# Attention value weighting: high and low value parts packed into one stationary operand, two accumulators per head pair, and a join step before the output split

A Trainium2 kernel in Tile, reviewed for correctness before it was run.

## The reference

~~~python
import math
import jax, jax.numpy as jnp
from jax import lax
import numpy as np
D_MODEL = 1024
BATCH = 1
SEQ = 512
DEPTH = 2
N_A = DEPTH // 2
N_B = DEPTH - N_A
CONV_W = 3
HEAD_DIM = 64
N_HEADS = D_MODEL // HEAD_DIM
N_KV_HEADS = 4
GROUP = N_HEADS // N_KV_HEADS
WINDOW = 128
BLOCK = 128
ROT_DIM = HEAD_DIM // 4
ROPE_THETA = 500000.0
D_FF = ((8 * D_MODEL // 3 + 255) // 256) * 256
EPS = 1e-6
NEG = -1e30
kernel_name = "yoco_shortconv_swa_sink_hybrid"
def rmsnorm(x, g):
    xf = x.astype(jnp.float32)
    r = lax.rsqrt(jnp.mean(xf * xf, axis=-1, keepdims=True) + EPS)
    return (xf * r).astype(x.dtype) * g
def rope_tables(seq_len, dtype):
    inv_freq = ROPE_THETA ** (-jnp.arange(0, ROT_DIM, 2, dtype=jnp.float32) / ROT_DIM)
    ang = jnp.arange(seq_len, dtype=jnp.float32)[:, None] * inv_freq[None, :]
    return jnp.cos(ang)[:, None, :].astype(dtype), jnp.sin(ang)[:, None, :].astype(dtype)
def partial_rotary(t, cos, sin):
    half = ROT_DIM // 2
    t1, t2, rest = t[..., :half], t[..., half:ROT_DIM], t[..., ROT_DIM:]
    return jnp.concatenate([t1 * cos - t2 * sin, t2 * cos + t1 * sin, rest], axis=-1)
def causal_depthwise_conv3(u, w):
    s = u.shape[1]
    up = jnp.pad(u, ((0, 0), (CONV_W - 1, 0), (0, 0)))
    return up[:, 0:s] * w[0] + up[:, 1:s + 1] * w[1] + up[:, 2:s + 2] * w[2]
def short_conv_mixer(h, w_in, conv_w, w_out):
    bcx = h @ w_in
    b_gate, c_gate, u = jnp.split(bcx, 3, axis=-1)
    y = b_gate * causal_depthwise_conv3(c_gate * u, conv_w)
    return y @ w_out
def swiglu(h, w_gate_up, w_down):
    g, u = jnp.split(h @ w_gate_up, 2, axis=-1)
    return (jax.nn.silu(g) * u) @ w_down
def sliding_window_sink_attention(q, k, v, sinks):
    bsz, s = q.shape[0], q.shape[1]
    nb = s // BLOCK
    qb = q.reshape(bsz, nb, BLOCK, N_KV_HEADS, GROUP, HEAD_DIM)
    def with_prev(t):
        tb = t.reshape(bsz, nb, BLOCK, N_KV_HEADS, HEAD_DIM)
        prev = jnp.concatenate([jnp.zeros_like(tb[:, :1]), tb[:, :-1]], axis=1)
        return jnp.concatenate([prev, tb], axis=2)
    kk, vv = with_prev(k), with_prev(v)
    scale = 1.0 / math.sqrt(HEAD_DIM)
    scores = jnp.einsum('bnqhgd,bnkhd->bnhgqk', qb, kk).astype(jnp.float32) * scale
    qi = jnp.arange(BLOCK)[:, None]
    kj = jnp.arange(2 * BLOCK)[None, :]
    diff = BLOCK + qi - kj
    band = (diff >= 0) & (diff < WINDOW)
    not_pad = (jnp.arange(nb)[:, None, None] > 0) | (kj[None] >= BLOCK)
    valid = band[None] & not_pad
    scores = jnp.where(valid[None, :, None, None], scores, NEG)
    sink = jnp.broadcast_to(
        sinks.astype(jnp.float32).reshape(N_KV_HEADS, GROUP)[None, None, :, :, None, None],
        scores.shape[:-1] + (1,))
    probs = jax.nn.softmax(jnp.concatenate([scores, sink], axis=-1), axis=-1)[..., :-1]
    out = jnp.einsum('bnhgqk,bnkhd->bnqhgd', probs.astype(v.dtype), vv)
    return out.reshape(bsz, s, N_HEADS * HEAD_DIM)
def setup_inputs(seed: int = 0) -> dict:
    key = jax.random.key(seed)
    ks = jax.random.split(key, 24)
    f32 = jnp.float32
    D, F = D_MODEL, D_FF
    QD = N_HEADS * HEAD_DIM
    KVD = N_KV_HEADS * HEAD_DIM
    def nrm(k, shape, fan_in):
        return jax.random.normal(k, shape, f32) * (fan_in ** -0.5)
    def gain(k, shape):
        return 1.0 + 0.05 * jax.random.normal(k, shape, f32)
    return {
        "x": jax.random.normal(ks[0], (BATCH, SEQ, D), f32),
        "a_pre_norm": gain(ks[1], (N_A, D)),
        "a_w_in": nrm(ks[2], (N_A, D, 3 * D), D),
        "a_conv_w": nrm(ks[3], (N_A, CONV_W, D), CONV_W),
        "a_w_out": nrm(ks[4], (N_A, D, D), D),
        "a_post_norm": gain(ks[5], (N_A, D)),
        "ffn_pre_norm": gain(ks[6], (DEPTH, D)),
        "ffn_w_gate_up": nrm(ks[7], (DEPTH, D, 2 * F), D),
        "ffn_w_down": nrm(ks[8], (DEPTH, F, D), F),
        "ffn_post_norm": gain(ks[9], (DEPTH, D)),
        "kv_norm": gain(ks[10], (D,)),
        "w_kv": nrm(ks[11], (D, 2 * KVD), D),
        "b_pre_norm": gain(ks[12], (N_B, D)),
        "b_w_q": nrm(ks[13], (N_B, D, QD), D),
        "b_sinks": 0.5 * jax.random.normal(ks[14], (N_B, N_HEADS), f32),
        "b_w_o": nrm(ks[15], (N_B, QD, D), QD),
        "b_post_norm": gain(ks[16], (N_B, D)),
    }
def reference(x, a_pre_norm, a_w_in, a_conv_w, a_w_out, a_post_norm,
              ffn_pre_norm, ffn_w_gate_up, ffn_w_down, ffn_post_norm,
              kv_norm, w_kv,
              b_pre_norm, b_w_q, b_sinks, b_w_o, b_post_norm):
    bsz, s, _ = x.shape
    cos, sin = rope_tables(s, x.dtype)
    h = x
    for l in range(DEPTH):
        if l < N_A:
            mix = short_conv_mixer(rmsnorm(h, a_pre_norm[l]), a_w_in[l], a_conv_w[l], a_w_out[l])
            h = h + rmsnorm(mix, a_post_norm[l])
        else:
            j = l - N_A
            if j == 0:
                kv = rmsnorm(h, kv_norm) @ w_kv
                k_sh, v_sh = jnp.split(kv, 2, axis=-1)
                k_sh = partial_rotary(k_sh.reshape(bsz, s, N_KV_HEADS, HEAD_DIM), cos, sin)
                v_sh = v_sh.reshape(bsz, s, N_KV_HEADS, HEAD_DIM)
            q = (rmsnorm(h, b_pre_norm[j]) @ b_w_q[j]).reshape(bsz, s, N_HEADS, HEAD_DIM)
            q = partial_rotary(q, cos, sin)
            attn = sliding_window_sink_attention(q, k_sh, v_sh, b_sinks[j]) @ b_w_o[j]
            h = h + rmsnorm(attn, b_post_norm[j])
        ff = swiglu(rmsnorm(h, ffn_pre_norm[l]), ffn_w_gate_up[l], ffn_w_down[l])
        h = h + rmsnorm(ff, ffn_post_norm[l])
    return h
_drawn_inputs = setup_inputs
def setup_inputs(seed=0):
    import zlib
    import numpy as np
    out = dict(_drawn_inputs(seed))
    spreads = {}
    factors = {'b_sinks': 5.944}
    for name, (base, spread) in spreads.items():
        noise = np.random.default_rng([zlib.crc32(name.encode()), seed]).standard_normal(out[name].shape)
        drawn = base * np.exp(spread * noise) if base else spread * noise
        out[name] = __import__('jax').numpy.asarray(drawn.astype(out[name].dtype))
    for name, factor in factors.items():
        out[name] = (out[name] * factor).astype(out[name].dtype)
    return out
~~~

## The kernel before

This version passed the check below.

Parts that the change does not touch are left out, as marked.

~~~python
from contextlib import ExitStack
import numpy as np
import concourse.bass as bass
import concourse.tile as tile
from concourse import mybir
from concourse._compat import with_exitstack
from concourse.masks import make_identity
F32 = mybir.dt.float32
F32R = mybir.dt.float32r
AF = mybir.ActivationFunctionType
ALU = mybir.AluOpType
PSUM = bass.MemoryType.PSUM
P = 128
D = 1024
S = 512
KT = D // P
F = 2816
NF = F // P
ROUNDS = [(0, 6), (6, 10), (10, 14), (14, 18), (18, 22)]
PLAIN = 2
ADDED = (1, 2, 3, 4, 5, 7)
BEGIN = {
    "c0": "g00", "c1": "g01", "c3": "g02", "c4": "d00", "c6": "g03", "o0": "g04", "o1": "d01",
    "0f1": "g05", "0p0": "g06", "0p1": "d02", "0p2": "g07", "0p3": "g08", "0s1": "g09", "0p6": "d03",
    "a0": "g10", "a1": "g11", "a3": "g12", "a4": "d10", "a6": "g13", "a7": "g14", "a8": "d11",
    "1f0": "g15", "1f1": "g16", "1p0": "d12", "1p2": "g17", "1p3": "g18", "1s1": "g19", "1p6": "d13",
}
CONV = (
    "c2 u2 b2 c3 u3 b3 c4 u4 b4 c5 u5 P1 P5 b5 P6 P3 c6 P7 P2 u6 P4 b6 w0 c7 u7 w1 b7 w2 w3"
)
LAST = (9, 6, 4, 2)
WARM = 9
LEAD = 2
LINE_LEAD = 3
EARLY_IN, REST_IN = 2, 0
ORDER = (
    "R- S0 T0 T1 O- Q0 M0 Q1 Z0 P0 P1 S1 T2 T3 L0 Q2 L1 G M1 E00 E01 k H- g0 Q3 P2 P3 E10 E11 Z1 z0 W0 L2 L3 A A A N0 W1 W2 N1 W3 g1 z1"
)
NEXT = (0, 1, 2, 3, 4, 6, 7)
STEP = {
    "S": "scores", "M": "maxima", "E": "exponents", "N": "normalise", "T": "turn", "P": "high",
    "L": "low", "W": "weigh", "O": "out", "Q": "project", "R": "rotate", "H": "split",
    "G": "weights", "Z": "project", "z": "out",
}
N_SLOT, N_WIDE, N_RAW, N_W = 35, 18, 7, 4
BOTH = 4
EARLY = 4
HD = 64
NH = 16
NKV = 4
NB = 4
EPS = 1e-6
G_APRE, G_KV, G_BPRE = 0, 8, 16
G_FPRE = (24, 32)
G_CONV = 40
N_GAIN = 64
B_CONV, B_ATT, B_FFN = 0, 1, (2, 3)
@with_exitstack
def yoco_kernel(
    ctx: ExitStack,
    tc: tile.TileContext,
    xT: bass.AP,
    x: bass.AP,
    gains: bass.AP,
    behind: bass.AP,
    sinks: bass.AP,
    tables: bass.AP,
    w_in: bass.AP,
    w_ob: bass.AP,
    w_out: bass.AP,
    w_gu: bass.AP,
    w_gb: bass.AP,
    w_dn: bass.AP,
    w_k: bass.AP,
    w_v: bass.AP,
    w_q: bass.AP,
    w_o: bass.AP,
    out: bass.AP,
):
    nc = tc.nc
    E = mybir.EngineType
    ALL = {E.PE, E.DVE, E.Activation, E.Pool}
    const = ctx.enter_context(tc.tile_pool(name="const", bufs=1))
    big = ctx.enter_context(tc.tile_pool(name="big", bufs=N_SLOT))
    wides = ctx.enter_context(tc.tile_pool(name="wides", bufs=N_WIDE))
    wraw = ctx.enter_context(tc.tile_pool(name="wraw", bufs=N_RAW))
    wsp = ctx.enter_context(tc.tile_pool(name="wsp", bufs=N_W))
    small = ctx.enter_context(tc.tile_pool(name="small", bufs=3))
    hbm = ctx.enter_context(tc.tile_pool(name="hbm", bufs=1, space=bass.MemoryType.DRAM))
    ps_mm = ctx.enter_context(tc.tile_pool(name="ps_mm", bufs=4, space=PSUM))
    ps_sc = ctx.enter_context(tc.tile_pool(name="ps_sc", bufs=2, space=PSUM))
    ps_pt = ctx.enter_context(tc.tile_pool(name="ps_pt", bufs=2, space=PSUM))
# ... lines 93 to 96 left out
    def slot(s, dt=F32, w=S):
        return big.tile([P, w], dt, tag="slot", name=name(s), padded_shape=[P, S])
    def wide(s, dt=F32):
        return wides.tile([P, D], dt, tag="wide", name=name(s))
    def halves(s, dt=F32):
        w = wide(s, dt)
        return w[:, :S], w[:, S:]
    turn = [0]
    def bank(s, pool=None):
        if pool is None:
            pool = (ps_mm, ps_sc, ps_mm, ps_pt)[turn[0] % 4]
            turn[0] += 1
        return pool.tile([P, S], F32, tag="bank", name=name(s))
    gt = const.tile([P, N_GAIN], F32, name="gt")
    ident = const.tile([P, P], F32, name="ident")
    make_identity(nc, ident)
    ones = const.tile([P, P], F32, name="ones")
    nc.vector.memset(ones, 1.0)
    ones_r = const.tile([P, P], F32R, name="ones_r")
    nc.vector.memset(ones_r.bitcast(F32), 1.0)
    mhalf = const.tile([P, 4], F32, name="mhalf")
    nc.vector.memset(mhalf, -0.5)
    mask = const.tile([P, 2 * P], F32, name="mask")
    snk = const.tile([P, NH], F32, name="snk")
    nsnk = const.tile([P, NH], F32, name="nsnk")
    hs = [None] * NB
    kept = [hbm.tile([P, D], F32, name=f"kept{t}") for t in range(NB)]
    def g(col, k):
        return gt[:, col + k : col + k + 1]
    def fetch(src, n=D):
        raw = wraw.tile([P, D], F32, tag="raw", name=name("raw"))
        dst = raw[:, :n]
        if len(src.shape) == 3:
            src, dst = src.rearrange("k p c -> p k c"), dst.rearrange("p (k c) -> p k c", c=S)
        nc.sync.dma_start(dst, src)
        return raw
    class Two:
        def __init__(self, s, dt):
            self.of = [slot(s, dt) for _ in range(2)]
        def __getitem__(self, at):
            h = at[1].start // S
            return self.of[h][:, at[1].start - h * S : at[1].stop - h * S]
    def split_weights(src, raw=None, slots=False):
        if raw is None:
            raw = fetch(src)
        if slots:
            hi, lo = Two("whi", F32R), Two("wlo", F32R)
            for h in range(2):
                c = slice(h * S, (h + 1) * S)
                nc.scalar.activation(hi[:, c], raw[:, c], AF.Copy)
                nc.vector.tensor_tensor(out=lo[:, c], in0=raw[:, c], in1=hi[:, c].bitcast(F32),
                                        op=ALU.subtract)
            return hi, lo
        hi = wsp.tile([P, D], F32R, tag="whi", name=name("whi"))
        lo = wsp.tile([P, D], F32R, tag="wlo", name=name("wlo"))
        nc.scalar.activation(hi, raw, AF.Copy)
        nc.vector.tensor_tensor(out=lo, in0=raw, in1=hi.bitcast(F32), op=ALU.subtract)
        return hi, lo
    def mm3(out, whi, wlo, xhi, xlo, start, stop, **kw):
        nc.tensor.matmul(out, whi, xlo, start=start, stop=False, **kw)
        nc.tensor.matmul(out, whi, xhi, start=False, stop=False, **kw)
        nc.tensor.matmul(out, wlo, xhi, start=False, stop=stop, **kw)
    def project(ps, w, x, c0=0, c1=S):
        whi, wlo = w
        for k in range(KT):
            kk = slice(k * P, (k + 1) * P)
            mm3(ps[:, c0:c1], whi[:, kk], wlo[:, kk], x[k][0][:, c0:c1], x[k][1][:, c0:c1],
                k == 0, k == KT - 1)
    def unit(ps, t, ws, x, ks, n, k0=0, c0=0, c1=S):
        tk = slice(t * P, (t + 1) * P)
        for k in ks:
            w = ws[k // 2]
            kk = slice((k % 2) * S + c0, (k % 2) * S + c1)
            mm3(ps, x[k0 + k][0][:, tk], x[k0 + k][1][:, tk], w[0][:, kk], w[1][:, kk],
                k == 0, k == n - 1)
    xt = [halves("xt") for _ in range(KT // 2)]
    xt = [xt[k // 2][k % 2] for k in range(KT)]
    first = [wraw.tile([P, D], F32, tag="raw", name=name("raw")) for _ in range(3)]
# ... lines 175 to 193 left out
    class Update:
        def __init__(self, mix, gain, gpres):
            self.mix, self.gpres, self.gain = mix, gpres, gain
            self.s, self.v, self.r = (
                small.tile([P, n], F32, tag=tag, name=name(tag))
# ... lines 199 to 207 left out
        def take(self, t, half, ps):
            m = self.mix[t][:, half * S : (half + 1) * S]
            nc.vector.tensor_tensor(out=m, in0=ps, in1=m, op=ALU.add)
        def square_mix(self, t, half):
            m = self.mix[t][:, half * S : (half + 1) * S]
# ... lines 213 to 215 left out
        def take_quarter(self, t, c, ps):
            m = self.mix[t][:, S + c : S + c + 256]
            i = 2 * t
            if c:
                nc.vector.tensor_scalar(out=self.s[:, i : i + 1], in0=self.s[:, i : i + 1],
                                        scalar1=self.s[:, 8:9], scalar2=EPS, op0=ALU.add,
                                        op1=ALU.add)
            nc.vector.tensor_tensor(out=m, in0=ps[:, :256], in1=m, op=ALU.add)
            if not c:
                nc.scalar.activation(self.junk[:, S : S + 256], m, AF.Square, scale=1 / 32,
                                     accum_out=self.s[:, 8:9])
                return
            nc.vector.tensor_tensor_reduce(out=self.junk[:, S : S + 256], in0=m, in1=m,
                                           scale=1 / D, scalar=self.s[:, i : i + 1],
                                           op0=ALU.mult, op1=ALU.add,
                                           accum_out=self.v[:, t : t + 1])
            nc.gpsimd.tensor_tensor(out=self.r[:, t : t + 1], in0=self.v[:, t : t + 1],
                                    in1=mhalf[:, :1], op=ALU.pow)
        def scale(self, t, half):
            c = slice(half * S, (half + 1) * S)
            m = self.mix[t][:, c]
            nc.vector.tensor_tensor(out=m, in0=m, in1=self.G[:, c], op=ALU.mult)
        def mean(self, t):
            nc.vector.tensor_scalar(
                out=self.v[:, t : t + 1], in0=self.s[:, 2 * t : 2 * t + 1],
                scalar1=self.s[:, 2 * t + 1 : 2 * t + 2], scalar2=EPS, op0=ALU.add, op1=ALU.add,
            )
            nc.gpsimd.tensor_tensor(out=self.r[:, t : t + 1], in0=self.v[:, t : t + 1],
                                    in1=mhalf[:, :1], op=ALU.pow)
        def update(self, t, c0=0, c1=D):
            c = slice(c0, c1)
            nc.vector.scalar_tensor_tensor(
                out=hs[t][:, c], in0=self.mix[t][:, c], scalar=self.r[:, t : t + 1],
                in1=hs[t][:, c], op0=ALU.mult, op1=ALU.add,
            )
            if self.leaves:
# ... lines 252 to 255 left out
        def mean2(self, t):
            i = 4 + t
            nc.vector.tensor_scalar(
                out=self.v[:, i : i + 1], in0=self.s[:, 8 + t : 9 + t], scalar1=EPS,
                scalar2=None, op0=ALU.add,
            )
            nc.gpsimd.tensor_tensor(out=self.r[:, i : i + 1], in0=self.v[:, i : i + 1],
                                    in1=mhalf[:, :1], op=ALU.pow)
        def norm(self, t):
            self.xn[t] = wide("xn")
            nc.scalar.activation(self.xn[t], hs[t], AF.Copy, scale=self.r[:, 4 + t : 5 + t])
        def turn(self, b, ts):
            hf = ts[0] // 2
            if (b, hf) not in self.banks:
                self.banks[b, hf] = bank("xt", (ps_pt, ps_sc)[b % 2])
            ps = self.banks[b, hf]
            for f in (b, b + 4):
                for t in ts:
                    c = (f // 4) * 256 + (t % 2) * P
                    nc.tensor.transpose(ps[:, c : c + P], self.xn[t][:, f * P : (f + 1) * P],
                                        ident)
        def split(self, n, f, hf):
            if self.x[n][f] is None and n == 0 and f < BOTH:
                two = wide("xhl", F32R)
# ... lines 280 to 328 left out
    class Ahead:
# ... lines 330 to 339 left out
        def hi(self):
            raw = self.raws.pop(0)
            hi = wsp.tile([P, D], F32R, tag="whi", name=name("whi"))
            lo = wsp.tile([P, D], F32R, tag="wlo", name=name("wlo"))
# ... lines 344 to 353 left out
    class Raw:
# ... lines 355 to 358 left out
        def fetch(self):
            self.tile, c = wraw.tile([P, D], F32, tag="raw", name=name("raw")), 0
# ... lines 361 to 367 left out
    class Job:
        alone = slots = False
        begun = None
        def __init__(self, raws, run, then=None, make=None):
            self.raws, self.run, self.then, self.make = raws, run, then, make
        def add(self):
            if self.make:
                raw = self.raws[0].tile
                nc.vector.tensor_tensor(out=raw, in0=raw, in1=self.raws[1].tile, op=ALU.add)
        def prepare(self):
# ... lines 378 to 384 left out
            hi = wsp.tile([P, D], F32R, tag="whi", name=name("whi"))
            lo = wsp.tile([P, D], F32R, tag="wlo", name=name("wlo"))
# ... lines 387 to 389 left out
            self.w = hi, lo
    def in_line(jobs, late, paced=True):
        raws = []
        for j, job in enumerate(jobs):
# ... lines 394 to 419 left out
    class Sums:
        def __init__(self, blocks, shape, every=True):
            self.blocks = blocks
            n = 4 if every else 2
            self.sums = [hbm.tile(shape, F32, name=name("hsum")) for _ in range(n)]
# ... lines 425 to 434 left out
    def issue(n, behind=None):
        for dst, src, op in issues[:n]:
# ... lines 437 to 443 left out
            if behind is not None:
                tc.add_manual_dep(
# ... lines 446 to 466 left out
    def pair_sums(gr, to):
# ... lines 468 to 476 left out
        def first():
            nc.scalar.activation(h, a11, AF.Copy)
            nc.vector.tensor_tensor(out=lo, in0=a11, in1=h.bitcast(F32), op=ALU.subtract)
        def add(p, q, u, v, w):
            nc.vector.tensor_tensor(out=p, in0=u, in1=v, op=ALU.subtract)
            nc.vector.scalar_tensor_tensor(out=q, in0=p if w is a11 else s2, scalar=-1.0,
                                           in1=w, op0=ALU.mult, op1=ALU.subtract)
        def split(src):
            hi, lo = slot("ahi", F32R), slot("alo", F32R)
            nc.scalar.activation(hi, src, AF.Copy)
# ... lines 487 to 531 left out
    cols = small.tile([P, 4], F32, tag="cols", name=name("cols"))
    ws = [[wsp.tile([P, D], F32R, tag=tag, name=name(tag)) for tag in ("whi", "wlo")]
# ... lines 534 to 536 left out
    sums = small.tile([P, 4], F32, tag="sums", name=name("sums"))
# ... lines 538 to 541 left out
    with tc.manual_schedule(engines=ALL):
        warm = small.tile([P, 1], F32, tag="warm", name=name("warm"))
# ... lines 544 to 559 left out
        FIRST = {0: [(0, 0, P), (0, P, 384)], 1: [(0, 384, 768)], 2: [(0, 768, D), (1, 0, S)],
# ... lines 561 to 588 left out
        v = small.tile([P, 4], F32, tag="v", name=name("v"))
# ... lines 590 to 606 left out
    res.leaves = True
    def conv(f, pc=None, pu=None, pb=None):
        eng = nc.gpsimd if f < KT - 1 else nc.vector
        cr, ur = halves("cru")
        cu, t = halves("cut")
        br, y = halves("bry")
        if f < KT // 2:
            if f % 2 == 0:
                both.append(wide("yy"))
            y = both[-1][:, f % 2 * S : (f % 2 + 1) * S]
        def first(pc):
            nc.vector.tensor_tensor(out=cr, in0=pc, in1=rows, op=ALU.mult)
        def second(pu):
# ... lines 620 to 629 left out
        def third(pb):
            nc.vector.tensor_tensor(out=br, in0=pb, in1=rows, op=ALU.mult)
            eng.tensor_tensor(out=y, in0=t, in1=br, op=ALU.mult)
        def split():
            hi, lo = slot("yhi", F32R), slot("ylo", F32R)
            nc.scalar.activation(hi, y, AF.Copy)
# ... lines 636 to 675 left out
    with tc.manual_schedule(engines=ALL):
# ... lines 677 to 702 left out
        ws = [line[f"w{n}"].w for n in range(4)]
    def tile_done(res, t, square=True):
        if t > 0:
            res.mean2(t - 1)
# ... lines 707 to 809 left out
    def ffn(l, before, ahead, gain, gpres, following):
# ... lines 811 to 825 left out
        def gate_jobs(q, factors, out, to, then):
# ... lines 827 to 844 left out
            def take(p):
                x, y, z = (banks.get(c) for c in "XYZ")
                st, u, gr = kept
                g0, g1 = (gr.rearrange("p (e h c) -> p e h c", e=2, h=2)[:, :, h]
                          for h in range(2))
                def add(out, a, b):
                    nc.vector.tensor_tensor(out=out, in0=a, in1=b, op=ALU.add)
                if p == 2:
# ... lines 853 to 941 left out
        with tc.manual_schedule(engines=ALL):
# ... lines 943 to 946 left out
            def then(hf, k):
                if hf == 0 and k in (5, 6):
                    for b in ((0, 1), (2, 3))[k - 5]:
                        before.turn(b, (2,))
                if hf == 0 and k == 6:
                    for b in range(4):
                        before.turn(b, (3,))
                    for f in range(KT):
                        before.split(0, f, 1)
                    for b in range(4):
                        before.keep(b, 1)
                if hf == 1 and k == 1:
                    factors.update(before.factors())
                if hf == 1 and k == 3:
                    sum_on(f"{l}f0")
            factors = {}
# ... lines 963 to 967 left out
            jobs, behind_one = [], []
            for rd, (f0, f1) in enumerate(ROUNDS):
                last = rd == len(ROUNDS) - 1
                for f in range(max(f0, PLAIN), f1, 2):
                    q = (f - PLAIN) // 2
                    jobs += gate_jobs(q, factors, pair_acts if last else pair_sums, acts[rd],
                                      lambda q=q: sum_on(f"{l}p{q}"))
                    if behind_one and not (last and f < f1 - 2):
                        jobs += behind_one.pop()
                if last:
# ... lines 978 to 986 left out
            for at, job in zip(LAST, closing):
                job.slots = True
                jobs.insert(len(jobs) - at, job)
            in_line(jobs, late)
            if l == 1:
                nc.gpsimd.drain()
        res = Update(mix, gain, gpres)
        res.load()
# ... lines 995 to 998 left out
        if gpres:
            ahead = Ahead(following)
            with tc.manual_schedule(engines=ALL):
                close(ws, acts[-1], 0, res, ahead, sooner=True)
            return res, ahead
        with tc.manual_schedule(engines=ALL):
            for t in range(NB):
                for half in range(2):
                    if (t, half) == (NB - 1, 1):
                        for c in (0, 256):
                            ps = bank("pmix")
                            unit(ps[:, :256], t, ws[2:], acts[-1], range(n), n, 0, c, c + 256)
                            res.take_quarter(t, c, ps)
# ... lines 1012 to 1014 left out
                    else:
                        ps = bank("pmix")
                        unit(ps, t, ws[2 * half :], acts[-1], range(n), n)
                        res.take(t, half, ps)
# ... lines 1019 to 1034 left out
    wk, wv = ahead.ready[:2], ahead.ready[2:4]
    pk = [bank("pk", ps_mm) for _ in range(2)]
    pv2 = [bank("pv", ps_mm) for _ in range(2)]
    pv = [pv2[j // 2][:, (j % 2) * 256 : (j % 2 + 1) * 256] for j in range(NB)]
    def values(j, k):
        w = wv[k // 4]
        kk = slice((k % 4) * 256, (k % 4 + 1) * 256)
        tk = slice(j * P, (j + 1) * P)
        mm3(pv[j], xkv[k][0][:, tk], xkv[k][1][:, tk], w[0][:, kk], w[1][:, kk],
            k == 0 and j % 2 == 0, k == KT - 1 and j % 2 == 1, skip_group_check=True)
    swap = [(i + 8) % 16 if i < 16 else i for i in range(32)]
    ctab, stab = slot("ctab"), slot("stab")
    for i, t in enumerate((ctab, stab)):
        nc.sync.dma_start(t, tables[:, i * S : (i + 1) * S])
    def rope_begin(ps):
        sh = slot("sh")
        nc.vector.stream_shuffle(sh, ps, swap)
        a = slot("ra")
        nc.vector.tensor_tensor(out=a, in0=ps, in1=ctab, op=ALU.mult)
        return sh, a
    def rope_turn(sh, eng):
        eng.tensor_tensor(out=sh, in0=sh, in1=stab, op=ALU.mult)
    def rope_add(sh, a, eng):
        eng.tensor_tensor(out=a, in0=a, in1=sh, op=ALU.add)
        return a
    def rope(ps, eng):
# ... lines 1061 to 1063 left out
    def rope_split(a, eng, large=False):
        hi, lo = halves("rhl", F32R) if large else (slot("rhi", F32R), slot("rlo", F32R))
        nc.scalar.activation(hi, a, AF.Copy)
        eng.tensor_tensor(out=lo, in0=a, in1=hi.bitcast(F32), op=ALU.subtract)
        return hi, lo
    class Queries:
# ... lines 1070 to 1072 left out
        def weights(self):
            self.w = split_weights(w_q[self.t])
        def project(self, part):
            if part == 0:
                self.ps = bank("pq", ps_pt if self.t < 2 else ps_mm)
            whi, wlo = self.w
            for k in (2 * part, 2 * part + 1):
                kk = slice(k * P, (k + 1) * P)
                mm3(self.ps, whi[:, kk], wlo[:, kk], *xq[k], k == 0, k == KT - 1)
        def rotate(self, eng=nc.gpsimd):
            self.rot = rope(self.ps, eng)
        def split(self, eng=nc.gpsimd):
            self.hi, self.lo = rope_split(self.rot, eng, True)
    class Heads:
        def __init__(self, t):
            self.t = t
            self.pss, self.pe, self.nm, self.sums, self.turned = {}, {}, {}, {}, {}
        def spans(self, half):
            return [(i, slice(i * 256, i * 256 + (P if half == i == 0 else 256)))
                    for i in range(2)]
        def scores(self, half):
            khi, klo = ks[self.t // 4]
            qhi, qlo = qs[self.t].hi, qs[self.t].lo
            pool = ps_mm if half and self.t in NEXT else ps_sc
            self.pss[half] = pss = [bank("psc", pool) for _ in range(2)]
            for i, cc in self.spans(half):
                n = 2 * half + i
                q = slice(n * P, (n + 1) * P)
                kk = slice(max(n - 1, 0) * P, max(n + 1, 2) * P)
                cc = slice(i * 256, (i + 1) * 256)
                rows = [slice(e * HD, (e + 1) * HD) for e in range(2)]
                for i, (x, y) in enumerate(((qhi, klo), (qhi, khi), (qlo, khi))):
                    for e, r in enumerate(rows):
                        nc.tensor.matmul(pss[e][:, cc], x[r, q], y[r, kk], start=i == 0,
                                         stop=i == 2)
        def maxima(self, half):
            pss = self.pss[half]
            nm = small.tile([P, 2, 2], F32, tag="nm", name=name("nm"))
            pe = [slot("s") for _ in range(2)]
            self.pe[half], self.nm[half] = pe, nm
            for i, cc in self.spans(half):
                for e in range(2):
                    h = 2 * self.t + e
                    nc.vector.tensor_tensor_reduce(
                        out=pe[e][:, cc], in0=pss[e][:, cc],
                        in1=mask[:, 256 - (cc.stop - cc.start) :],
                        scale=-0.125, scalar=nsnk[:, h : h + 1], op0=ALU.add, op1=ALU.min,
                        accum_out=nm[:, e, i : i + 1],
                    )
        def exponents(self, half, i):
            pe, nm = self.pe[half], self.nm[half]
            if i == 0:
                se = small.tile([P, 2, 2], F32, tag="se", name=name("se"))
                rs = small.tile([P, 2, 2], F32, tag="rs", name=name("rs"))
# ... lines 1127 to 1130 left out
                nc.scalar.activation(
                    pe[e][:, cc], pe[e][:, cc], AF.Exp, bias=nm[:, e, i : i + 1],
                    scale=-1.0, accum_out=rs[:, e, i : i + 1],
                )
            if i == 1:
                for e in range(2):
                    h = 2 * self.t + e
                    nc.scalar.activation(se[:, e], nm[:, e], AF.Exp, bias=snk[:, h : h + 1])
        def normalise(self, half):
            se, rs = self.sums[half]
            pe = self.pe[half]
            nc.vector.tensor_tensor(out=se, in0=se, in1=rs, op=ALU.add)
            rd = small.tile([P, 2, 2], F32, tag="rd", name=name("rd"))
            nc.vector.reciprocal(out=rd, in_=se)
            for i, cc in self.spans(half):
                for e in range(2):
                    nc.vector.tensor_scalar(
                        out=pe[e][:, cc], in0=pe[e][:, cc], scalar1=rd[:, e, i : i + 1],
                        scalar2=None, op0=ALU.mult,
                    )
        def turn(self, j):
            pt = bank("pt", ps_pt)
            nq = 2 if j < NB - 1 else 1
            for e in range(2):
                for typ in range(nq):
                    n = j + typ
                    c = (n % 2) * 256 + (P if typ == 0 and n > 0 else 0)
                    nc.tensor.transpose(
                        pt[:, (e * nq + typ) * P : (e * nq + typ + 1) * P],
                        self.pe[n // 2][e][:, c : c + P], ident,
                    )
            if nq == 2:
                phi, plo = slot("phi", F32R), slot("plo", F32R)
                self.turned[j] = phi, plo, pt, phi, plo
            else:
                view = [p.rearrange("p (e c) -> p e c", e=2)[:, :, P:] for p in last_p]
                self.turned[j] = *last_p, pt[:, :256].rearrange("p (e c) -> p e c", e=2), *view
        def high(self, j):
            _, _, pt, phi, plo = self.turned[j]
            nc.scalar.activation(phi, pt, AF.Copy)
        def low(self, j):
            _, _, pt, phi, plo = self.turned[j]
            nc.vector.tensor_tensor(out=plo, in0=pt, in1=phi.bitcast(F32), op=ALU.subtract)
        def weigh(self, j):
            if j == 0:
                self.po = bank("po", ps_mm)
            hk = 2 * (self.t // 4)
            phi, plo = self.turned[j][:2]
            q = min(j, NB - 2) * P
            for e in range(2):
                vc = slice((2 * hk + e) * HD, (2 * hk + 2 + e) * HD)
                pc = slice(e * 256, (e + 1) * 256)
                mm3(self.po[:, q : q + 256], vt[j][0][:, vc], vt[j][1][:, vc],
                    phi[:, pc], plo[:, pc], j == 0 and e == 0, j == NB - 1 and e == 1,
                    skip_group_check=True)
        def out(self):
            if self.t < BOTH:
                hi, lo = halves("ohl", F32R)
            else:
                hi, lo = slot("ohi", F32R), slot("olo", F32R)
            nc.scalar.activation(hi, self.po, AF.Copy)
            nc.vector.tensor_tensor(out=lo, in0=self.po, in1=hi.bitcast(F32), op=ALU.subtract)
            at.append((hi, lo))
    class Early:
        def __init__(self, u):
            self.half, self.t = u // NB, u % NB
        def project(self):
            self.ps = bank("pe", ps_mm)
            unit(self.ps, self.t, early_w[2 * self.half :], at, range(EARLY), EARLY)
        def out(self):
            if self.half == 0:
                mix_o[self.t] = wide("mixo")
            nc.scalar.activation(mix_o[self.t][:, self.half * S : (self.half + 1) * S], self.ps,
                                 AF.Copy)
    mix_o = [None] * NB
    early_w, rest_w = [], []
    qs = [Queries(t) for t in range(KT)]
    hp = [Heads(t) for t in range(KT)]
    early = [Early(u) for u in range(2 * NB)]
    at = []
    with tc.manual_schedule(engines=ALL):
        def splits(*ns):
            for n, f in ns:
                res.split(n, f, 0)
        def turn_on(b):
            res.turn(b, (2, 3))
            res.split(0, b, 1)
        res.mean(3)
        res.scale(3, 0)
        res.scale(3, 1)
        res.update(3)
        res.mean2(2)
        splits((0, 4), (0, 5), (1, 2), (1, 3))
        res.square(3)
        res.norm(2)
        res.mean2(3)
        splits((0, 6), (0, 7), (1, 0), (1, 1))
        res.norm(3)
        splits(*((1, f) for f in range(4, KT)))
        for hf in range(2):
            c = slice(hf * 256, (hf + 1) * 256)
            for k in range(KT):
                kk = slice(k * P, (k + 1) * P)
                for ps, (whi, wlo) in zip(pk, wk):
                    mm3(ps[:, c], whi[:, kk], wlo[:, kk], xkv[k][0][:, c], xkv[k][1][:, c],
                        k == 0, k == KT - 1)
                if hf == 0 and k == KT - 1:
                    turn_on(0)
                values(2 * hf, k)
                values(2 * hf + 1, k)
                if hf == 0 and k == KT - 1:
                    for b in range(1, 4):
                        turn_on(b)
            if hf == 0:
                for f in range(4, KT):
                    res.split(0, f, 1)
            if hf == 0:
                for f in range(KT):
                    res.split(1, f, 1)
                ahead.one()
        vt = [halves("vt", F32R) for _ in range(NB)]
        for pair in vt:
            for v in pair:
                nc.gpsimd.memset(v.bitcast(F32), 0.0)
        last_p = [slot("lp", F32R) for i in range(2)]
        for p in last_p:
            nc.gpsimd.memset(p.bitcast(F32), 0.0)
        qs[0].w = ahead.ready[4]
        for part in range(4):
            qs[0].project(part)
        ahead.hi()
        rot = rope(pk[0], nc.vector)
        ahead.lo()
        qs[1].w = ahead.ready[5]
        ks = [rope_split(rot, nc.vector)]
        begun_k = rope_begin(pk[1])
        qs[LEAD].weights()
        nc.scalar.activation(warm, ones[:, 0:1], AF.Exp)
        for part in range(4):
            qs[1].project(part)
        qs[0].rotate(nc.vector)
        dst = [[v.rearrange("p (h d) -> p h d", d=2 * HD)[:, :, :HD] for v in pair]
               for pair in vt]
        src = [p.rearrange("p (h d) -> p h d", d=HD) for p in pv]
        for j in range(NB):
            nc.scalar.activation(dst[j][0], src[j], AF.Copy)
        for j in range(NB):
            if j == 2:
                qs[0].split(nc.vector)
            nc.vector.tensor_tensor(out=dst[j][1], in0=src[j], in1=dst[j][0].bitcast(F32),
                                    op=ALU.subtract)
    with tc.manual_schedule(engines=ALL):
        sum_on("a0")
        for i in range(KT + 2):
            if i == KT:
                res = Update(mix_o, B_ATT, [G_FPRE[1]])
                res.leaves = True
                ahead = Ahead(first_weights(1))
            if i == KT + 1:
                res.load()
            order = ORDER
            if i in NEXT:
                order = order.replace("S1 ", "").replace("S0 ", "S0 S1 ")
            for c in order.split():
                if c == "A":
                    if i == KT:
                        ahead.one()
                    continue
                if c == "k":
                    if i == 3:
                        ks.append(rope_split(rot_k, nc.gpsimd))
                    continue
                late = c.endswith("-")
                op, n = c[0], [int(d) for d in c[1:].rstrip("-")]
                t = i - late
                if op == "g":
                    u = 2 * (t - EARLY - 1) + n[0]
                    if u in (-2, -1, 2, 3):
                        j = u + 2 if u < 0 else u
                        early_w.append(split_weights(w_o[j // 2, j % 2], slots=j >= EARLY_IN))
                    continue
                if op in "SMENTPLWO":
                    t -= op in "TPLWO"
                    of = hp
                elif op in "QRH":
                    t += LEAD
                    of = qs
                elif op == "G":
                    t += LEAD + 1
                    of = qs
                    if KT <= t < KT + 4:
                        j = t - KT
                        rest_w.append(split_weights(w_o[j // 2, 2 + j % 2], slots=j >= REST_IN))
                else:
                    t = 2 * (t - EARLY - 1) + n.pop(0)
                    of = early
                if 0 <= t < len(of) and not (op in "RH" and t < LEAD - 1):
                    getattr(of[t], STEP[op])(*n)
                if op == "H" and i == 1:
                    rope_turn(begun_k[0], nc.gpsimd)
                if op == "H" and i == 2:
                    rot_k = rope_add(*begun_k, nc.gpsimd)
                if op in "RH" and i <= KT:
                    issue(len(issues) // 2 if op == "R" else len(issues))
            if i <= KT:
                sum_on(f"a{i + 1}")
        close(rest_w, at, EARLY, res, ahead, lambda: sum_on(f"a{KT + 2}"), 1)
    ffn(1, res, ahead, B_FFN[1], [], [])
def _lay_out(x, a_pre_norm, a_w_in, a_conv_w, a_w_out, a_post_norm, ffn_pre_norm,
             ffn_w_gate_up, ffn_w_down, ffn_post_norm, kv_norm, w_kv, b_pre_norm, b_w_q,
             b_sinks, b_w_o, b_post_norm):
    c = np.ascontiguousarray
    def cols(v):
        return np.asarray(v).reshape(KT, P).T
    def stationary(w, n):
        w = np.asarray(w)
        k = w.shape[0] // P
        return w.reshape(k, P, n, P).transpose(2, 1, 0, 3).reshape(n, P, k * P)
    heads = np.arange(NH).reshape(NKV // 2, 2, NH // NKV).transpose(0, 2, 1).ravel()
    wq = np.asarray(b_w_q[0]).reshape(D, NH, HD)[:, heads].reshape(D, NH * HD)
    wo = np.asarray(b_w_o[0]).reshape(NH, HD, D)[heads].reshape(NH * HD, D)
    def moving(w):
        w = np.asarray(w)
        return w.reshape(-1, 2, P, 2, S).transpose(3, 0, 2, 1, 4).reshape(2, -1, P, 2 * S)
    def blocks(w):
        w = np.asarray(w).reshape(-1, 2, P, 2, S).transpose(1, 3, 0, 2, 4)
        return np.stack([w[0, 0], w[0, 1], w[1, 1], w[1, 0]])
    gains = np.concatenate(
# ... lines 1359 to 1366 left out
    tables[:, :S] = 1.0
    for b in (0, HD):
        tables[b : b + half, :S] = np.cos(ang)
        tables[b + half : b + 2 * half, :S] = np.cos(ang)
# ... lines 1371 to 1402 left out
def kernel(**inputs):
# ... lines 1404 to 1407 left out
    for n, a in _lay_out(**inputs).items():
        arrays[f"in_{n}_dram"] = a
        args.append(nc.dram_tensor(f"in_{n}_dram", a.shape, mybir.dt.from_np(a.dtype),
                                   kind="ExternalInput").ap())
    args.append(nc.dram_tensor("out_0_dram", (NB, P, D), F32, kind="ExternalOutput").ap())
# ... lines 1413 to 1417 left out
~~~

## The change

The change cuts the probability-times-value product from three matmuls to two per head and key block. The zero padding beside each head's values is replaced by the low part, so one 128-column stationary operand yields the high product on 64 partitions and the low product on the other 64. Each head of a pair accumulates in its own PSUM bank. A new `join` step moves the low half across and adds the two, and `out` then splits the sum as before, from SBUF. The packed values take one 512-column slot per key block instead of a padded wide pair, and the zeroing is dropped.

~~~diff
--- before.py
+++ after.py
@@ -33,14 +33,14 @@
 LEAD = 2
 LINE_LEAD = 3
 EARLY_IN, REST_IN = 2, 0
 ORDER = (
-    "R- S0 T0 T1 O- Q0 M0 Q1 Z0 P0 P1 S1 T2 T3 L0 Q2 L1 G M1 E00 E01 k H- g0 Q3 P2 P3 E10 E11 Z1 z0 W0 L2 L3 A A A N0 W1 W2 N1 W3 g1 z1"
+    "R- S0 T0 T1 O- Q0 M0 Q1 o- Z0 P0 P1 S1 T2 T3 L0 Q2 L1 G M1 E00 E01 k H- g0 Q3 P2 P3 E10 E11 Z1 z0 W0 L2 L3 A A A N0 W1 W2 N1 W3 g1 z1"
 )
 NEXT = (0, 1, 2, 3, 4, 6, 7)
 STEP = {
     "S": "scores", "M": "maxima", "E": "exponents", "N": "normalise", "T": "turn", "P": "high",
-    "L": "low", "W": "weigh", "O": "out", "Q": "project", "R": "rotate", "H": "split",
+    "L": "low", "W": "weigh", "O": "join", "o": "out", "Q": "project", "R": "rotate", "H": "split",
     "G": "weights", "Z": "project", "z": "out",
 }
 N_SLOT, N_WIDE, N_RAW, N_W = 35, 18, 7, 4
 BOTH = 4
@@ -1172,25 +1172,32 @@
             _, _, pt, phi, plo = self.turned[j]
             nc.vector.tensor_tensor(out=plo, in0=pt, in1=phi.bitcast(F32), op=ALU.subtract)
         def weigh(self, j):
             if j == 0:
-                self.po = bank("po", ps_mm)
+                self.po = [bank("po", ps_mm) for _ in range(2)]
             hk = 2 * (self.t // 4)
-            phi, plo = self.turned[j][:2]
             q = min(j, NB - 2) * P
+            for i, p in enumerate(self.turned[j][:2]):
+                for e in range(2):
+                    nc.tensor.matmul(self.po[e][:, q : q + 256],
+                                     vt[j][:, (hk + e) * P : (hk + e + 1) * P],
+                                     p[:, e * 256 : (e + 1) * 256], start=i == j == 0,
+                                     stop=i == 1 and j == NB - 1, skip_group_check=True)
+        def join(self):
+            self.o = slot("o")
+            rows = [slice(e * HD, (e + 1) * HD) for e in range(2)]
             for e in range(2):
-                vc = slice((2 * hk + e) * HD, (2 * hk + 2 + e) * HD)
-                pc = slice(e * 256, (e + 1) * 256)
-                mm3(self.po[:, q : q + 256], vt[j][0][:, vc], vt[j][1][:, vc],
-                    phi[:, pc], plo[:, pc], j == 0 and e == 0, j == NB - 1 and e == 1,
-                    skip_group_check=True)
+                nc.scalar.activation(self.o[rows[e]], self.po[e][rows[1 - e]], AF.Copy)
+            for e in range(2):
+                nc.vector.tensor_tensor(out=self.o[rows[e]], in0=self.po[e][rows[e]],
+                                        in1=self.o[rows[e]], op=ALU.add)
         def out(self):
             if self.t < BOTH:
                 hi, lo = halves("ohl", F32R)
             else:
                 hi, lo = slot("ohi", F32R), slot("olo", F32R)
-            nc.scalar.activation(hi, self.po, AF.Copy)
-            nc.vector.tensor_tensor(out=lo, in0=self.po, in1=hi.bitcast(F32), op=ALU.subtract)
+            nc.scalar.activation(hi, self.o, AF.Copy)
+            nc.vector.tensor_tensor(out=lo, in0=self.o, in1=hi.bitcast(F32), op=ALU.subtract)
             at.append((hi, lo))
     class Early:
         def __init__(self, u):
             self.half, self.t = u // NB, u % NB
@@ -1247,12 +1254,9 @@
             if hf == 0:
                 for f in range(KT):
                     res.split(1, f, 1)
                 ahead.one()
-        vt = [halves("vt", F32R) for _ in range(NB)]
-        for pair in vt:
-            for v in pair:
-                nc.gpsimd.memset(v.bitcast(F32), 0.0)
+        vt = [slot("vt", F32R) for _ in range(NB)]
         last_p = [slot("lp", F32R) for i in range(2)]
         for p in last_p:
             nc.gpsimd.memset(p.bitcast(F32), 0.0)
         qs[0].w = ahead.ready[4]
@@ -1268,18 +1272,17 @@
         nc.scalar.activation(warm, ones[:, 0:1], AF.Exp)
         for part in range(4):
             qs[1].project(part)
         qs[0].rotate(nc.vector)
-        dst = [[v.rearrange("p (h d) -> p h d", d=2 * HD)[:, :, :HD] for v in pair]
-               for pair in vt]
-        src = [p.rearrange("p (h d) -> p h d", d=HD) for p in pv]
+        dst = [v.rearrange("p (g a d) -> p g a d", g=2, d=HD) for v in vt]
+        src = [p.rearrange("p (g e d) -> p g e d", g=2, d=HD) for p in pv]
         for j in range(NB):
-            nc.scalar.activation(dst[j][0], src[j], AF.Copy)
+            nc.scalar.activation(dst[j][:, :, 0::3], src[j], AF.Copy)
         for j in range(NB):
             if j == 2:
                 qs[0].split(nc.vector)
-            nc.vector.tensor_tensor(out=dst[j][1], in0=src[j], in1=dst[j][0].bitcast(F32),
-                                    op=ALU.subtract)
+            nc.vector.tensor_tensor(out=dst[j][:, :, 1:3], in0=src[j],
+                                    in1=dst[j][:, :, 0::3].bitcast(F32), op=ALU.subtract)
     with tc.manual_schedule(engines=ALL):
         sum_on("a0")
         for i in range(KT + 2):
             if i == KT:
@@ -1308,10 +1311,10 @@
                     if u in (-2, -1, 2, 3):
                         j = u + 2 if u < 0 else u
                         early_w.append(split_weights(w_o[j // 2, j % 2], slots=j >= EARLY_IN))
                     continue
-                if op in "SMENTPLWO":
-                    t -= op in "TPLWO"
+                if op in "SMENTPLWOo":
+                    t -= op in "TPLWOo"
                     of = hp
                 elif op in "QRH":
                     t += LEAD
                     of = qs
~~~

## The check

The check is the build for the chip, then a run in the instruction-level simulator with its race detector on. The run must end, and the outputs must be finite and agree with the reference within bounds. The ways it can end:

A. it passes
B. a data race: two accesses to the same memory (SBUF, PSUM or DRAM) that nothing orders, a PSUM bank conflict among them
C. a semaphore race: a wait that different increments can meet, or an increment or clear that is not ordered with a wait and can change what the wait sees
D. deadlock or hang: instructions wait on each other for ever, whether the build finds the cycle, the simulator stops, or the run times out
E. NaN or inf turns up in an output or on the way
F. wrong values: finite, but they differ from the reference by more than the check allows
G. a read of memory that was never written or still holds another tile's data, or an access out of bounds
H. the build refuses the kernel: no space, an operand or instruction that the hardware rules do not allow, or a check of the builder such as low-precision accumulation
I. the chip stops the program with an error

## The review, before the run

**Layout (safe).** `dst` views a value tile as `(g a d)`, with `a` = hi0, lo0, lo1, hi1.
- `0::3` writes a = 0 and 3; `1:3` writes a = 1 and 2. All 512 columns are written, so the removed memset leaves no hole.
- Columns `(hk + e) * P` with `hk` 0 or 2 select `[hi0|lo0]` or `[lo1|hi1]` of the right group.
- `join` copies `po[e][rows[1 - e]]` (the low product) into `rows[e]` and adds `po[e][rows[e]]`. The sum is right and includes lo×lo.
- The ScalarE copy shifts 64 partitions, at quadrant-aligned starts. The VectorE add has one PSUM input and equal start partitions.

**PSUM flags (safe).** `start=i == j == 0` is true once per bank. The Trainium skill's PSUM page says this clears the bits of the whole bank, so columns first reached at j = 1 or 2 are overwritten and later ones add. The two groups lie in different banks.

**Step table (safe).** `o-` and `O-` both reach t = i-2, after `W3` of the previous trip. `join` precedes `out`.

**`ps_mm`, 4 banks.** In program order a trip fits. Held at the start are pq 1 and po 2. `R-` frees pq, `S1` adds 2 (4), `O-` frees 2, `Q0` and `Z0` add 2 (4). `M1` frees 2, `Z1` adds 1, `z0` frees 1, and `W0` adds 2 (4). There is no spare, so `W0` cannot run before `M1` has freed the score banks.

**Slots, `N_SLOT` = 35: least trust.** `vt` moves from `wides` to four `slot("vt", F32R)` held through the last `W`. `join` adds a short-lived fifth. The pool size is unchanged.

Count trip i = 7 on the old code at its fullest point, `P2`:
- `last_p`: 2.
- `rest_w` j = 0, 1, 2: 12, at four slots each through `Two`.
- `early_w` j = 2, 3: 8, read until `Z1` of i = 8.
- `ohi`/`olo` of t = 4 and 5: 4.
- `s` of t = 7: 4.
- phi and plo of j = 0 and 1, plus phi2: 5.

The total is 35 of 35. `ks` and the tables are already dead. The old kernel used the pool exactly.

Now add `vt`. When `G` begins at i = 7 the live slots are:
- 4 (`vt`) + 2 (`last_p`) + 8 (`rest_w`) + 8 (`early_w`) + 4 (`ohi`/`olo`) + 2 (`s` half 0) + 4 (phi/plo 0 and 1) = 32.

`G` needs four more. Three are granted, and the final `lo` subtraction on VectorE waits for a 36th slot. The next thing that could free one is `W0`, through phi0 and plo0.
- `W0` needs two `ps_mm` banks, but all four are held: two by half 1 of the scores, one by `Z0`, one by `Z1`.
- The score banks wait for `M1`, which is behind `G` on VectorE.
- The `Z0` bank waits for `z0`, which is behind `E10` on ScalarE, and that needs `M1`.

This closes a cycle, because `manual_schedule` keeps each engine in written order.

The cycle probably closes as early as i = 1. If `xq` takes 16 slots (its `split` body is not shown, but only n = 0 goes to wides), the live slots as `M1` begins are:
- 16 (`xq`) + 2 (tables) + 2 (`last_p`) + 4 (`vt`) + 2 (`ks`) + 2 (`begun_k`) + 2 (`s` half 0) + 4 (phi/plo) = 34, even after `H-` has freed the rotated query.

`M1` needs two. Its second write blocks. `W0` then gets `po[0]` but not `po[1]`, since two score banks and pq(3) hold the other three.

**Other suspicions.**
- Cross-engine ordering is derived from tile accesses, so a race is unlikely.
- SBUF size is unchanged, since the pool sizes did not move. `wides` loses four tenants.
- The strided three-free-dimension operands are unusual but legal. A builder refusal there is the main alternative.
- The numerics are no worse than before.

Chances: A 9%, B 1%, C 1%, D 78%, E 1%, F 3%, G 1%, H 5%, I 1%.

Forecast: D

## The result

The version deadlocked.

~~~text
DeadlockException: Deadlock detected!
Tile raw_1241_6754 (needed by I-6755, InstDMACopy from kernel.py::131) is waiting for a slot of tag 'raw' of pool 'wraw' (bufs=7); all of that tag's slots are held by raw_1041_5840, raw_1078_6014, raw_1115_6188, raw_1154_6367, raw_1163_6394, raw_1172_6450, raw_1198_6566.
Tile plo_1032_5799 (needed by I-5839, InstTensorTensor from kernel.py::1173) is waiting for a slot of tag 'slot' of pool 'big' (bufs=35); all of that tag's slots are held by ctab_942_5215, lp_980_5535, lp_981_5536, phi_1028_5791, phi_1031_5798, plo_1029_5792, ra_990_5580, rhi_987_5574, rlo_988_5575, s_1012_5703, s_1013_5704, s_1035_5808, s_1036_5809, sh_989_5578, stab_943_5216, vt_976_5531, vt_977_5532, vt_978_5533, vt_979_5534, xhi_948_5236, xhi_950_5240, xhi_957_5257, xhi_959_5261, xhi_962_5267, xhi_964_5271, xhi_966_5275, xhi_968_5279, xlo_949_5237, xlo_951_5241, xlo_958_5258, xlo_960_5262, [cut]
Tile pt_1040_5829 (needed by I-5830, InstMatmult from kernel.py::1158) is waiting for a slot of tag 'bank' of pool 'ps_pt' (bufs=2); all of that tag's slots are held by pt_1030_5793, pt_1037_5822.
If the tiles on a line above must be live at the same time, raise bufs= for their tag or give some of them another tag.
  line 1416, in kernel: with tile.TileContext(nc) as tc:
~~~

## The repair

A later version passed the same check. Against the failing version:

~~~diff
--- before.py
+++ after.py
@@ -1249,19 +1249,19 @@
                     for b in range(1, 4):
                         turn_on(b)
             if hf == 0:
                 for f in range(4, KT):
                     res.split(0, f, 1)
             if hf == 0:
                 for f in range(KT):
                     res.split(1, f, 1)
                 ahead.one()
-        vt = [slot("vt", F32R) for _ in range(NB)]
+        vt = [v for _ in range(NB // 2) for v in halves("vt", F32R)]
         last_p = [slot("lp", F32R) for i in range(2)]
         for p in last_p:
             nc.gpsimd.memset(p.bitcast(F32), 0.0)
         qs[0].w = ahead.ready[4]
         for part in range(4):
             qs[0].project(part)
         ahead.hi()
         rot = rope(pk[0], nc.vector)
         ahead.lo()
~~~

## Why

**Fault.** The line `vt = [slot("vt", F32R) for _ in range(NB)]` moves four long-lived tiles from `wides` into `big`. That pool keeps `N_SLOT` = 35 slots, and the four tiles live until the last `W` step.

**The trip.** The names place the stop in trip i = 1.
- `s_1012` and `s_1013` are the half 1 scores that `M1` of trip 0 wrote for head pair 0. Thirteen names follow: `se` and `rs` twice, one `rhl`, `rd` twice, `sh` and `ra`, and four score banks.
- `T0` then takes 1027 to 1029 and `T1` takes 1030 to 1032. `Q0` takes 1033, and `M0` takes 1034 to 1036.
- `T2` takes 1037 to 1039, `T3` takes `pt_1040`, and `G` fetches `raw_1041`.
- No `o` tile stands between `plo_1032` and `s_1035`, so `join` has not run yet.

**The cycle, in code order.** In `ORDER` of that trip, `T2 T3` stand before `L0 Q2 L1`.
- `T3` on TensorE comes first. It needs a bank of `ps_pt` (bufs=2) for `pt_1040`. `pt_1030` from `T1` and `pt_1037` from `T2` hold both. The last reader of `pt_1030` is `L1`; that of `pt_1037` is `L2`, later still on VectorE.
- `L1` on VectorE comes later. It needs a slot for `plo_1032` (line 1173, `out=plo`). All 35 are held.

**The 35.**

| Tiles | Slots |
|---|---|
| `xhi`/`xlo` | 16 |
| `ctab`, `stab` | 2 |
| `lp` | 2 |
| `vt` | 4 |
| `rhi_987`, `rlo_988` | 2 |
| `sh_989`, `ra_990` | 2 |
| `s_1012`, `s_1013` | 2 |
| `s_1035`, `s_1036` | 2 |
| `phi_1028`, `plo_1029`, `phi_1031` | 3 |

The next slots to come free are `s_1012` and `s_1013`. Head pair 0's `T1`, `T2` and `T3` read them, so `T3` is the last reader. `phi_1028` and `plo_1029` wait for `W0`, which is behind `T3` on TensorE. `sh_989` is read again by `rope_add` in trip 2. So `L1` waits for `T3`, and `T3` waits for `L1`.

Before the change, 31 of these 35 slots would have been held. `T3` could wait for `L1` without harm, because `L1` did not depend on `T3`. The four `vt` tiles created that dependence.

**The `raw` line is a consequence.** `raw_1041` is still needed by the `lo` subtraction of `G`, which stands behind `L1` on VectorE. The later fetches pile up behind it until all seven `wraw` slots are held.

**Repair.** Its only changed line is `vt = [v for _ in range(NB // 2) for v in halves("vt", F32R)]`. It takes two tiles of `wides`, where the old kernel held four, and cuts each into two 512-column views. Of the tiles in the table, 31 then remain in `big`, and `plo_1032` would be the 32nd. This cures the cause, since the demand itself is gone and no check is relaxed. The packed layout, the two `po` banks, `join` and the removed memset are unchanged in the version that passed, so none of them stops the build by itself. `join` still takes a slot of `big`, and the passing run shows there is room for it.

**Not settled.** The holder list is cut after 31 names. The last four are taken to be `xlo` tiles, which completes eight pairs and the total of 35. Whether a larger `N_SLOT` would also work, and whether it would fit in SBUF, was not run.

## On a chip

The build refuses this kernel, so nothing reaches a chip. If the same waits were emitted, VectorE and TensorE would wait on each other for ever; the Trainium skill's page "Debugging Trainium Hangs" lists unsatisfiable waits as a cause of hangs. This rests on the tool message and that page; no chip run is shown.

## The review in hindsight

The review chose the right letter and the right cause: four `vt` tiles added to a pool left at 35. The deciding step was to stop at "The pool size is unchanged" and count live slots trip by trip. It also named trip i = 1, and guessed from little code that the 16 `xq` slots were there.

The cycle it described is not the one reported. It wrote "the live slots as `M1` begins are", reached 34, and had `W0` and `ps_mm` close the ring. That count has only one pair of `s` tiles and both `phi`/`plo` pairs, so it assumed that `T3` and `L1` were already done.

`ps_pt` is opened with `bufs=2`, `ORDER` has `T2 T3` before `L0 Q2 L1`, and `low` reads `pt`. So `T3` cannot run before `L1`, and head pair 0's half 1 `s` tiles are still held when `L1` asks for its slot. That gives 35 held at `L1`, two steps earlier in `ORDER` (`L1 G M1`) and with no part for `ps_mm`.

Its first and longest count, for i = 7, is neither confirmed nor refuted, because the build stopped in trip 1.

## What to carry to other kernels

When a change moves long-lived tiles into a shared pool, recount that pool at every first write in each trip, even if the tiles became smaller in total. Count with the engine orders and the other pools in mind: a slot comes free only after the last reader of its tile has run, and here that reader was waiting for a PSUM bank that the very step wanting the slot was to release. A full list of holders names the pool, while the cycle is found by asking, for each holder, what its last reader waits for.
